# A change to a kernel

A Trainium2 kernel in raw Bass. Each change is traced through the code before it is run; then its result is given, and at the end why.

## The inputs

From the reference program:

~~~python
D_MODEL = 1024
BATCH = 1
SEQ = 128
DEPTH = 2
DEC_BATCH = 1
DEC_SEQ = 512
PAST_LEN = 256
GRID_W = 64
HEAD_DIM = 64
N_Q_HEADS = 8
N_KV_HEADS = 2
GQA_GROUP = N_Q_HEADS // N_KV_HEADS
ATTN_WIDTH = N_Q_HEADS * HEAD_DIM
KV_WIDTH = N_KV_HEADS * HEAD_DIM
CONV_WIDTH = D_MODEL // 2
CONV_K = 3
POOL_WIDTH = D_MODEL // 2
POOL_WINDOWS = (2, 4, 8, 16)
POOL_GROUP = POOL_WIDTH // len(POOL_WINDOWS)
MIX_WIDTH = CONV_WIDTH + ATTN_WIDTH
EVEN_IN = 3 * CONV_WIDTH + ATTN_WIDTH + 2 * KV_WIDTH
ODD_IN = ATTN_WIDTH + 2 * KV_WIDTH + POOL_WIDTH
EVEN_SPLITS = (CONV_WIDTH, 2 * CONV_WIDTH, 3 * CONV_WIDTH, 3 * CONV_WIDTH + ATTN_WIDTH, 3 * CONV_WIDTH + ATTN_WIDTH + KV_WIDTH)
ODD_SPLITS = (ATTN_WIDTH, ATTN_WIDTH + KV_WIDTH, ATTN_WIDTH + 2 * KV_WIDTH)
Q_BLOCK = 128
WINDOW = 128
D_FF = 2816
N_EXPERTS = 8
TOP_K = 2
D_FF_EXPERT = 1024
ROPE_THETA = 10000.0
EPS = 1e-6
N_EVEN = (DEPTH + 1) // 2
N_ODD = DEPTH // 2
kernel_name = 'hybrid_flow_prefix_trunk'
~~~

The reference program's inputs, by name, type and shape:

~~~text
x_prompt: float32 [1, 128, 1024]
x_sample: float32 [1, 512, 1024]
cache_k: float32 [1, 2, 2, 256, 64]
cache_v: float32 [1, 2, 2, 256, 64]
c: float32 [1, 1024]
c_ctx: float32 [1024]
norm1: float32 [2, 1024]
norm2: float32 [2, 1024]
w_mod: float32 [2, 1024, 6144]
b_mod: float32 [2, 6144]
ev_w_in: float32 [1, 1024, 2304]
ev_conv: float32 [1, 3, 512]
ev_q_norm: float32 [1, 64]
ev_k_norm: float32 [1, 64]
ev_w_out: float32 [1, 1024, 1024]
od_w_in: float32 [1, 1024, 1280]
od_q_norm: float32 [1, 64]
od_k_norm: float32 [1, 64]
od_sink: float32 [1, 8]
od_pool_w: float32 [1, 4, 128, 128]
od_pool_scale: float32 [1, 512]
od_w_out: float32 [1, 1024, 1024]
ffn_w1: float32 [1, 1024, 2816]
ffn_w3: float32 [1, 1024, 2816]
ffn_w2: float32 [1, 2816, 1024]
moe_router: float32 [1, 1024, 8]
moe_router_b: float32 [1, 8]
moe_w1: float32 [1, 8, 1024, 1024]
moe_w3: float32 [1, 8, 1024, 1024]
moe_w2: float32 [1, 8, 1024, 1024]
~~~

## The kernel

This version passes the check below. Parts that the changes do not touch are left out, as marked.

~~~python
from contextlib import ExitStack
import concourse.bass as bass
from concourse import mybir
F32 = mybir.dt.float32
F32R = mybir.dt.float32r
I32 = mybir.dt.int32
U32 = mybir.dt.uint32
ALU = mybir.AluOpType
ACT = mybir.ActivationFunctionType
AX = mybir.AxisListType.X
P = 128
D = 1024
KT = D // P
LAT, CTX = 512, 128
TOK = LAT + CTX
TT = TOK // P
HALF = TOK // 2
# ... lines 18 to 21 left out
NMOD = 6 * D // P
SLAB = 256
NE = 8
MOD_FIRST = 16
# ... lines 26 to 37 left out
PADW = 8 + LAT + 16 + CTX + 8
# ... lines 39 to 67 left out
_KEPT = [("bmod", 2 * NMOD), ("norm1", 2 * KT), ("norm2", 2 * KT), ("conv", 12),
         ("pscale", 4), ("gain", 4), ("sink", 8), ("rbias", NE), ("edge", 64), ("ident", P), ("ones", P)]
# ... lines 70 to 95 left out
def attn_tiles(layer, u):
    if u >= CTX_UNITS:
        return [((PAST + LAT) // P, 0, 4, {})]
    out = []
    for t in range((PAST + LAT) // P):
        b = t - PAST // P
        if layer == 0 or b < 0:
            out.append((t, 0, 4, {}))
        else:
# ... lines 105 to 111 stand in the diff
        def sem(name):
            return ctx.enter_context(nc.semaphore(name))
        xT = sb("xT", [P, KT, TOK])
        raw = [sb(f"raw{i}", [P, 8, SLAB]) for i in range(2)]
        w_hi = [sb(f"w_hi{i}", [P, 8, SLAB], F32R) for i in range(2)]
        w_lo = [sb(f"w_lo{i}", [P, 8, SLAB], F32R) for i in range(2)]
        modraw = [sb(f"modraw{i}", [P, D]) for i in range(2)]
        kept = sb("kept", [P, NKEPT])
        modv = sb("modv", [P, 2 * NMOD, 2])
        gainA = sb("gainA", [P, KT, 2])
        scond = sb("scond", [P, 2, D])
        tmpA = sb("tmpA", [P, 2 * PADW])
        tmpB = sb("tmpB", [P, 2 * PADW])
        def kp(name, a=0, n=None):
            at, full = KEPT[name]
            return kept[:, at + a:at + (full if n is None else a + n)]
        def tA(c, n=TOK):
            return tmpA[:, c * PADW:c * PADW + n]
        def tB(c, n=TOK):
            return tmpB[:, c * PADW:c * PADW + n]
        with ExitStack() as r:
            mod_first = [sb("mod_first0", [P, 8, D], F32, r)]
            with ExitStack() as r2:
                mod_first.append(sb("mod_first1", [P, 8, D], F32, r2))
# ... lines 136 to 140 left out
        with ExitStack() as r:
# ... lines 142 to 151 left out
            with ExitStack() as r2:
                tok = sb("tok", [P, TT, D], F32, r2)
                six = sb("six", [P, 6, D], F32, r2)
# ... lines 155 to 165 left out
        with ExitStack() as r:
            raw.append(sb("raw2", [P, 8, SLAB], F32, r))
# ... lines 168 to 171 left out
        with ExitStack() as r:
# ... lines 173 to 180 left out
            spread = sb("spread", [P, 5 * P], F32, r)
# ... lines 182 to 200 left out
        ident, ones = kp("ident"), kp("ones")
        rowmax = sb("rowmax", [P, 2, 4])
        rowmax_r = sb("rowmax_r", [P, 2, 4], F32R)
        item_no = sb("item_no", [P, MAX_ITEMS + 1], I32)
        gslot = sb("gslot", [P, 2])
        from_row = sb("from_row", [P, 2], U32)
        to_row = sb("to_row", [P, 2], U32)
        turn = sb("turn", [P, 1])
# ... lines 209 to 214 stand in the diff
        po, prow = popr[:, 0:512], popr[:, 512:1024]
        mod_prod = popr
        kept_in, x_in, mixer_in, route_in, pool_moved = (sem(n) for n in ("kept_in", "x_in", "mixer_in", "route_in", "pool_moved"))
        slab_in = [sem(f"slab_in{i}") for i in range(3)]
# ... lines 219 to 224 stand in the diff
        tile_free = [sem(f"tile_free{i}") for i in range(2)]
        pm_done, pm_free, po_done, po_free = sem("pm_done"), sem("pm_free"), sem("po_done"), sem("po_free")
        sq_ready, sq_used, scaled, h_hi_done, h_ready = (sem(n) for n in ("sq_ready", "sq_used", "scaled", "h_hi_done", "h_ready"))
        prod_hi, prod_lo = sem("prod_hi"), sem("prod_lo")
        zsq_ready, zsq_used, rstd_ready, rotated, k_hi_done = (sem(n) for n in ("zsq_ready", "zsq_used", "rstd_ready", "rotated", "k_hi_done"))
        pooled, pool_hi, pads_zero = sem("pooled"), sem("pool_hi"), sem("pads_zero")
        pool_step, cached_ready, keys_ready, q_hi_done, q_lo_done, max_ready, max_turned, max_in, sink_in = (sem(n) for n in (
            "pool_step", "cached_ready", "keys_ready", "q_hi_done", "q_lo_done", "max_ready", "max_turned", "max_in", "sink_in"))
        scores_done, exp_done, values_done, inverse_done, out_ready, out_hi_done, out_kept = (sem(n) for n in (
            "scores_done", "exp_done", "values_done", "inverse_done", "out_ready", "out_hi_done", "out_kept"))
        kv_out = sem("kv_out")
        gap_ready, gap_exp, mask_ready, routed = (sem(n) for n in ("gap_ready", "gap_exp", "mask_ready", "routed"))
        eps_set = sem("eps_set")
        onehot_ready, from_found, from_kept, to_kept, dve_step = (
            sem(n) for n in ("onehot_ready", "from_found", "from_kept", "to_kept", "dve_step"))
        rows_in, rows_out, x_out, turned = (sem(n) for n in ("rows_in", "rows_out", "x_out", "turned"))
        slots_set, meta_ready, meta_out, slots_in = (sem(n) for n in ("slots_set", "meta_ready", "meta_out", "slots_in"))
        gates_out, gates_in, gates_ready = (sem(n) for n in ("gates_out", "gates_in", "gates_ready"))
        g_hi_done, out_done, y_kept = (sem(n) for n in ("g_hi_done", "out_done", "y_kept"))
# ... lines 244 to 246 left out
        def banks(pair):
            return pair[:].rearrange("p (h n) -> p h n", h=2)[:, :, 0:HALF]
        pieces = ((0, HALF, 0), (HALF, LAT, 0), (LAT, TOK, 1))
        def at_bank(a, b):
            return slice(a, b) if b <= HALF else slice(512 + a - HALF, 512 + b - HALF)
# ... lines 252 to 255 left out
        def half(n, it=0, step=0):
            return n // 2 + it * (step // 2)
        def taken(eng, t, it=0, step=0):
# ... lines 259 to 270 left out
        def gather_banks(pair):
            return two(pair[:])[:, :, 0:2 * CAP]
        def out_bank(m, sl, n):
            return (popr, pm)[n % 2][0:m, 512 * sl:512 * sl + SLAB]
# ... lines 275 to 298 left out
                unit(u, u + 1 if u + 1 < UNITS else None, 0)
        def head(u, i):
            g = u % 2
            return slice(4 * g, 4 * g + 4) if u >= CTX_UNITS else bass.ds(i + (4 * g + u // 2), 1)
        def key_step(l, u, k=0):
            return STEPS * l + (6 * u + k if u <= CTX_UNITS else 6 * CTX_UNITS + u - CTX_UNITS + k)
# ... lines 305 to 318 stand in the diff
                    sp.wait_ge(w_lo_done, i * 2 + (c - 1))
                    sp.dma_start(raw[c][:], ws_d[bass.ds(i * 2 + c, 1)].rearrange("a p (k n) -> (a p) k n", k=8)
                                 ).then_inc(slab_in[c], 16)
            for c in range(2):
                sp.wait_ge(w_lo_done, S_MOE - 1 + c)
                sp.dma_start(raw[c][:], ws_d[S_MOE + c].rearrange("p (k n) -> p k n", k=8)).then_inc(slab_in[c], 16)
            for t in range(TT):
                taken(sp, T_X + t)
                sp.dma_start(y_d[t * P:(t + 1) * P], six[:, t]).then_inc(x_out, 16)
            for sl in range(2):
                sp.dma_start(y_d[TOK + sl * P:TOK + (sl + 1) * P], six[:, sl]).then_inc(x_out, 16)
            for t in range(TT):
                taken(sp, T_TOK + t)
                sp.dma_start(rows_d[t * P:(t + 1) * P], tok[:, t]).then_inc(rows_out, 16)
            sp.wait_ge(tile_done, T_MOE)
            sp.dma_start(raw[2][:], ws_d[S_MOE + 2].rearrange("p (k n) -> p k n", k=8)).then_inc(slab_in[2], 16)
            sp.wait_ge(meta_out, 16 * 2 * TT)
            sp.dma_start(slots[:], slots_d.rearrange("(p c) n -> p c n", c=COLS)).then_inc(slots_in, 16)
            last_item = items(sp)
            def load(j, c, e):
                sp.wait_ge(w_lo_done, slabs_done(j, c - 3))
                c %= ITEM_SLABS
                sp.dma_start(raw[c % 3][:], ws_d[bass.ds(e * ITEM_SLABS + (S_MOE + c), 1)].rearrange("a p (k n) -> (a p) k n", k=8)
                             ).then_inc(slab_in[c % 3], 16)
            def item(j, last):
                e = sp.value_load(item_no[0:1, bass.ds(j, 1)], min_val=0, max_val=NE - 1)
                for c in range(3, ITEM_SLABS):
                    load(j, c, e)
                if not last:
                    e = sp.value_load(item_no[0:1, bass.ds(j + 1, 1)], min_val=0, max_val=NE - 1)
                    for c in range(ITEM_SLABS, ITEM_SLABS + 3):
                        load(j, c, e)
            each_item(sp, last_item, item)
            sp.wait_ge(x_out, 16 * (TT + 2))
            sp.wait_ge(kv_out, 64)
        @block.gpsimd
        def _(pool):
            def squares(n, kts):
                for kt in kts:
                    pool.wait_ge(sq_ready, KT * n + kt + 1)
                    if n or kt:
                        pool.wait_ge(sq_used, (KT - 1) * n + kt)
                    if kt == 0:
                        ins = nc.gpsimd.tensor_copy(tB(1), tA(0))
# ... lines 363 to 370 stand in the diff
            def alone(ins):
                steps[0] += 1
                ins.then_inc(pool_step, 1)
                pool.wait_ge(pool_step, steps[0])
            def load_mods(a, b):
                with pool.Fori(a, b) as i:
                    for c in range(2):
                        pool.wait_ge(mod_used, i * 4 + 2 * (MOD_FIRST + c - 1))
                        pool.dma_start(modraw[c][:], wmod_d[bass.ds(i * 2 + (MOD_FIRST + c), 1)].rearrange("a p k -> (a p) k")
                                       ).then_inc(mod_in[c], 16)
            def attention(l):
                G = nc.gpsimd
                pool.wait_ge(tile_done, T_ATT[l])
                pool.dma_start(spread[0:10], spread_d).then_inc(spread_in, 16)
# ... lines 385 to 400 left out
                G.tensor_copy(ident_r[:], ident).then_inc(cached_ready, 1)
# ... lines 402 to 413 left out
            for n in range(4):
                load_mods(9 + n, 10 + n)
                squares(1, range(2 * n, min(2 * n + 2, KT - 1)))
            load_mods(13, (2 * NMOD - MOD_FIRST) // 2)
            squares(2, range(KT - 1))
            pool.dma_start(slots_d, slots0_d).then_inc(slots_set, 16)
            pool.wait_ge(mod_kept, 5)
            for x in range(2):
                pool.dma_start(gates_d[x].rearrange("(k p) -> p k", p=P), modv[:, NMOD + 40:NMOD + 48, x],
                               allow_slow_non_contiguous=True).then_inc(gates_out, 16)
            pool.wait_ge(gates_out, 32)
            for x in range(2):
                pool.dma_start(modraw[x][:], gates_d[x:x + 1].to_broadcast([P, D])).then_inc(gates_in, 16)
# ... lines 427 to 429 left out
            squares(3, range(KT - 1))
            pool.wait_ge(tile_done, T_OUT[1] + 8)
            pool.wait_ge(kv_out, 64)
            pool.dma_start(route[:], route_d).then_inc(route_in, 16)
            pool.dma_start(iota[:], iota_d).then_inc(pool_moved, 16)
            def take_turn():
                nc.gpsimd.tensor_tensor(turn[:], ident[:, 0:1], ident[:, 0:1], ALU.mult).then_inc(turned, 1)
            def gather(j):
                for sl, (_, n) in enumerate(SLOT_TILES):
                    pool.indirect_dma_start(rows[0:n, sl], None, rows_d, bass.IndirectOffsetOnAxis(ap=from_row[0:n, sl:sl + 1], axis=0)
                                            ).then_inc(rows_in, 16)
            def item(j, last):
# ... lines 442 to 451 left out
                for sl, (_, n) in enumerate(SLOT_TILES):
                    pool.indirect_dma_start(y_d, bass.IndirectOffsetOnAxis(ap=to_row[0:n, sl:sl + 1], axis=0), y[0:n, sl], None,
                                            compute_op=ALU.add).then_inc(pool_moved, 16)
# ... lines 455 to 461 left out
            for c in range(2):
                for t in range(TT):
                    pool.indirect_dma_start(slots_d, bass.IndirectOffsetOnAxis(ap=slot_no[:, c * TT + t:c * TT + t + 1], axis=0),
# ... lines 465 to 471 left out
        def _(pe):
            mm = nc.tensor.matmul
            def tile_slot(t, it, step):
                if t >= 2 or step:
                    pe.wait_ge(tile_free[t % 2], half(t, it, step))
                return pp[t % 2]
            def three(out, a_hi, a_lo, b_hi, b_lo, first, last, n):
                for x, y, f in ((a_hi, b_hi, first), (a_hi, b_lo, False), (a_lo, b_hi, False)):
                    end = last and x is a_lo
                    for lo, hi in ((0, HALF), (HALF, TOK)) if n == TOK else ((0, n),):
                        ins = mm(out[:, at_bank(lo, hi)], x, y[:, lo:hi], start=f, stop=end)
# ... lines 483 to 501 left out
                        w = (slice(None), kt, slice(c * P, c * P + P))
                        ins = three(out, w_hi[s % 2][w], w_lo[s % 2][w], b_hi[:, kt], b_lo[:, kt], kt == 0, kt == kk - 1, n)
                    ins.then_inc(tile_done, 1)
            def h_written(n):
                return lambda kt: pe.wait_ge(h_ready, KT * n + kt + 1)
# ... lines 507 to 513 stand in the diff
                    if last_tile:
                        pe.wait_ge(sq_ready, KT * (n + 1))
                    for lo, hi in ((0, HALF), (HALF, TOK)):
                        last = mm(pm[:, at_bank(lo, hi)], ones, src[:, lo:hi], start=not last_tile, stop=bool(last_tile))
                last.then_inc(pm_done, 1)
                if n == 3:
                    for t in range(TT):
                        out = tile_slot(T_X + t, 0, 0)
                        for kt in range(KT):
                            last = nc.tensor.transpose(out[:, kt * P:(kt + 1) * P], xT[:, kt, t * P:(t + 1) * P], ident)
# ... lines 524 to 535 left out
            def pool_product(g):
# ... lines 537 to 539 left out
                for a, b, x in pieces:
                    at = a + (8 if x == 0 else CTX0 - LAT)
                    last = mm(pm[:, at_bank(a, b)], mx("poolw", g * P, P), tB((g + 1) % 2, PADW)[:, at:at + b - a],
                              start=True, stop=True)
                last.then_inc(pm_done, 1)
            def qk_norm(l):
# ... lines 546 to 550 left out
                for t in range(TT):
                    last = nc.tensor.transpose(pm[:, t * P:(t + 1) * P], v[:, t * P:(t + 1) * P], ident)
                last.then_inc(pm_done, 1)
                use_pm(M_VAR[l])
                for j in range(5):
                    pe.wait_ge(zsq_ready, 5 * l + j + 1)
                    for lo, hi in ((0, HALF), (HALF, TOK)):
                        last = mm(pm[0:10, at_bank(lo, hi)], mx("heads", 10 * j, 10), tA(j % 2)[:, lo:hi], start=j == 0, stop=j == 4)
                    last.then_inc(zsq_used if j < 4 else pm_done, 1)
                pe.wait_ge(rstd_ready, l + 1)
                pe.wait_ge(spread_in, 16 * (l + 1))
                for j in range(6):
                    use_pm(M_VAR[l] + 1 + j)
                    if j < 5:
                        for lo, hi in ((0, HALF), (HALF, TOK)):
                            last = mm(pm[:, at_bank(lo, hi)], spread[0:10, P * j:P * j + P], tA(0)[0:10, lo:hi], start=True, stop=True)
                        last.then_inc(pm_done, 1)
                    if j:
                        if O_ROT[l] + j - 1:
                            pe.wait_ge(po_free, O_ROT[l] + j - 1)
                        mm(po, mx("rot"), norm_row(j - 1)[:, 0:LAT], start=True, stop=True).then_inc(po_done, 1)
            def attention(l):
# ... lines 573 to 575 left out
                def max_scores(u, b, i):
# ... lines 577 to 579 left out
                    for k0, n, mask in attn_blocks(l, u)[b]:
                        last = mm(out[:, at:at + n], qA[u % 2][:, b * P:(b + 1) * P], keysA[u % 2][:, k0:k0 + n],
                                  start=True, stop=mask is None)
                        if mask is not None:
                            last = mm(out[:, at:at + n], ident_r[:], masks_r[:, mask], start=False, stop=True)
# ... lines 585 to 664 left out
            def routing():
# ... lines 666 to 671 left out
                last.then_inc(pm_done, 1)
# ... lines 673 to 680 left out
                last.then_inc(pm_done, 1)
# ... lines 682 to 691 left out
                last.then_inc(pm_done, 1)
                for t in range(2, TT):
                    token_major(t)
            def experts():
# ... lines 696 to 701 left out
                def gather(j, x, t):
                    out = tile_slot(t, j, ITEM_TILES)
                    for kt in range(4):
                        at = kt // 2 * 512 + kt % 2 * CAP
                        for sl, (s0, n) in enumerate(SLOT_TILES):
                            last = nc.tensor.transpose(out[:, at + s0:at + s0 + n], rows[0:n, sl, (4 * x + kt) * P:(4 * x + kt + 1) * P],
                                                       ident[0:n, 0:n])
# ... lines 709 to 761 left out
        def _(act):
            A = nc.scalar.activation
            def hi(s, it=0, step=0, tstep=0):
                act.wait_ge(slab_in[s % 2], half(s, it, step) * 16 + 16)
                if s >= 2:
                    act.wait_ge(tile_done, it * tstep + tiles_after(s - 2))
                A(w_hi[s % 2][:], raw[s % 2][:], ACT.Copy).then_inc(w_hi_done, 1)
            def squares(n, *kts):
                for kt in kts:
                    if n:
                        taken(act, (T_OUT[0], T_IN[1] - KT, T_OUT[1])[n - 1] + kt)
                    if kt >= 2:
                        act.wait_ge(sq_used, (KT - 1) * n + kt - 1)
                    A(tA(kt % 2), xT[:, kt], ACT.Square, scale=D ** -0.5).then_inc(sq_ready, 1)
            def norm(n):
# ... lines 777 to 788 stand in the diff
                        A(six[:, t], pp[(T_X + t) % 2][:, :], ACT.Copy).then_inc(tile_free[(T_X + t) % 2], 1)
                for kt in range(KT):
                    act.wait_ge(scaled, KT * n + kt + 1)
                    for x, (a, b) in enumerate(((0, LAT), (LAT, TOK))):
                        last = A((h32 if n == 3 else h_hi)[:, kt, a:b], tA(kt % 2)[:, a:b], ACT.Identity, bias=modv[:, NMOD * l + 24 * second + kt, x:x + 1])
                    last.then_inc(h_hi_done, 1)
            def copy_tile(t, dst):
                act.wait_ge(tile_done, t + 1)
                A(two(dst), banks(pp[t % 2]), ACT.Copy).then_inc(tile_free[t % 2], 1)
            def project_in(l):
                s, t = S_IN[l], T_IN[l]
                if l == 1:
                    act.wait_ge(pads_zero, 2)
                    for n in range(2):
                        hi(s + 1)
                        for c in range(2):
# ... lines 805 to 808 left out
                            for a, b, x in pieces:
                                at = a + (8 if x == 0 else CTX0 - LAT)
                                ins = A(tA(c, PADW)[:, at:at + b - a], pp[(t + c) % 2][:, at_bank(a, b)], ACT.Copy)
                            ins.then_inc(tile_free[(t + c) % 2], 1)
                        s, t = s + 1, t + 2
                for n in range(3):
                    hi(s + 1)
# ... lines 816 to 824 left out
                for n in range(2):
                    hi(s + 1)
                    for c in range(2):
                        copy_tile(t + c, tA(c))
                    hi(s + 2)
                    hi(s + 3)
                    for c in range(2):
                        taken(act, t + 4 + c)
                        A(mix_hi[:, 4 + 2 * n + c], tB(c), ACT.Copy).then_inc(prod_hi, 1)
                    s, t = s + 3, t + 6
            def pool_hi_part(g):
                act.wait_ge(pm_done, M_POOL + g + 1)
                A(two(mix_hi[:, 4 + g]), banks(pm), ACT.Copy, scale=kp("pscale", g, 1)).then_inc(pool_hi, 1)
            def qk_norm(l):
                act.wait_ge(pm_done, M_V[l] + 1)
                for g in range(2):
                    rows, _ = unit_rows(g)
                    last = A(vals[g][:, PAST // P:, rows], pm[:, 0:TOK].rearrange("p (t n) -> p t n", n=P)[:, :, rows], ACT.Copy)
                last.then_inc(pm_free, 1)
                def square(j):
                    A(tA(j % 2), norm_row(j), ACT.Square, scale=HD ** -0.5).then_inc(zsq_ready, 1)
# ... lines 846 to 850 left out
                act.wait_ge(pm_done, M_VAR[l] + 1)
                A(two(tA(0))[0:10], banks(pm)[0:10], ACT.Sqrt, bias=eps[0:10]).then_inc(pm_free, 1)
                act.wait_ge(rotated, 5 * l + 1)
                for g in range(2):
                    rows, _ = unit_rows(g)
                    A(keysA[g][rows, PAST:KEYS], k[rows], ACT.Copy).then_inc(k_hi_done, 1)
                    last = A(keysB[g][0:HD, PAST:KEYS], k[rows], ACT.Copy)
                last.then_inc(keys_ready, 1)
                act.dma_start(newk_d[l], k[:, LAT:TOK]).then_inc(kv_out, 16)
                act.dma_start(newv_d[l], v[:, LAT:TOK]).then_inc(kv_out, 16)
            def attention(l):
                act.wait_ge(rotated, 5 * l + 5)
                def q_hi(u, i):
                    for half_rows in (slice(0, HD), slice(HD, P)):
                        A(blocks(qA[u % 2][half_rows]), unit_q(u, i), ACT.Copy).then_inc(q_hi_done, 1)
                def max_row(u, i):
                    act.wait_ge(max_turned, i * 2 + (UNITS * l + u + 1))
                    row = qB[u % 2][HD:HD + 1]
                    A(row, prow[0:1, :], ACT.Copy).then_inc(max_in, 1)
# ... lines 870 to 885 left out
                def unit(u, nu, i):
# ... lines 887 to 895 left out
                    A(att_out(u), po, ACT.Copy).then_inc(po_free, 1)
# ... lines 897 to 899 left out
            def project_out(l):
                hi(S_OUT[l] + 1)
                for n in range(1, 4):
                    if S_OUT[l] + n + 1 < S_MOE:
                        hi(S_OUT[l] + n + 1)
                    squares(2 * l + 1, 2 * n - 2, 2 * n - 1)
            def ffn():
                act.wait_ge(kv_out, 32)
                s, t, p = S_FFN, T_FFN, P_FFN
                for hidden in FFN_PARTS:
                    hi(s + 1)
                    with act.Fori(0, hidden // 2) as i:
                        for c in range(2):
                            act.wait_ge(tile_done, i * 4 + (t + c + 1))
                            A(two(tA(c)), banks(pp[(t + c) % 2]), ACT.Silu).then_inc(tile_free[(t + c) % 2], 1)
                        hi(s + 2, i, 2, 4)
                        for c in range(2):
                            taken(act, t + 2 + c, i, 4)
                            A(fh_hi[:, bass.ds(i * 2 + c, 1)], tB(c).unsqueeze(1), ACT.Copy).then_inc(prod_hi, 1)
                        hi(s + 3, i, 2, 4)
                    s, t, p = s + hidden, t + 2 * hidden, p + hidden
                    for n in range(1, 4):
                        hi(s + n + 1)
                        if hidden == FFN_PARTS[-1]:
                            squares(2, 2 * n - 2, 2 * n - 1)
                    s, t = s + 4, t + 8
            def routing():
                act.wait_ge(pm_done, M_LOGIT + 1)
                A(two(tB(1))[0:NE], banks(pm)[0:NE], ACT.Copy).then_inc(pm_free, 1)
                for t in range(TT):
                    act.wait_ge(tile_done, T_TOK + t + 1)
                    A(tok[:, t], pp[(T_TOK + t) % 2][:, :], ACT.Copy).then_inc(tile_free[(T_TOK + t) % 2], 1)
                act.wait_ge(gap_ready, 1)
                A(rc[:, 4, 0:TT], rc[:, 4, 0:TT], ACT.Exp).then_inc(gap_exp, 1)
            def hi_item(j, c):
                c0 = c % ITEM_SLABS
                before = (28, 28, 0)[c0 % 3]
                act.wait_ge(slab_in[c0 % 3], j * 64 + 16 * (before + c // 3 + 1))
                A(w_hi[c0 % 3][:], raw[c0 % 3][:], ACT.Copy).then_inc(w_hi_done, 1)
            def experts():
                def turned(x, t, j):
                    act.wait_ge(tile_done, j * ITEM_TILES + (t + 1))
                    A(gathered_view(g_hi, x), gather_banks(pp[t % 2]), ACT.Copy).then_inc(g_hi_done, 1)
                def item(j, last):
                    for i in range(4):
# ... lines 945 to 947 left out
                        for m in range(2):
                            act.wait_ge(tile_done, j * ITEM_TILES + (t + m + 1))
                            A(tA(m, CAP), pp[(t + m) % 2][:, 0:CAP], ACT.Silu).then_inc(tile_free[(t + m) % 2], 1)
                        hi_item(j, 2 * i + 3)
                        for m in range(2):
                            act.wait_ge(tile_free[(t + m) % 2], half(t + 2 + m, j, ITEM_TILES) + 1)
                            A(e_hi[:, 2 * i + m], tB(m, CAP), ACT.Copy).then_inc(prod_hi, 1)
# ... lines 955 to 964 left out
                act.wait_ge(tile_done, T_OUT[1] + 8)
                for c in range(2):
                    hi_item(0, c)
                for x in range(2):
                    turned(x, T_MOE + x, 0)
                last_item = items(act)
# ... lines 971 to 978 stand in the diff
            attention(0)
            project_out(0)
            norm(1)
            ffn()
            norm(2)
# ... lines 984 to 991 left out
        def _(dve):
            V = nc.vector
            steps, kept_mods = [0], [0]
            def step(ins):
                steps[0] += 1
                ins.then_inc(dve_step, 1)
                dve.wait_ge(dve_step, steps[0])
            def lo(s, it=0, sstep=0):
# ... lines 1000 to 1011 stand in the diff
                        dve.wait_ge(mod_used, at * 2 + (2 * n + x))
                    V.scalar_tensor_tensor(mod_prod[:], w, 1.0, scond[:, x], ALU.mult, ALU.mult,
                                           accum_out=modv[:, bass.ds(at + n, 1), x:x + 1].rearrange("p a c -> p (a c)")
                                           ).then_inc(mod_used, 1)
            def mods(n0, count, it=0, step=0):
                for c in range(count):
                    n = n0 + c
                    dve.wait_ge(mod_in[n % 2], it * (16 * step // 2) + 16 * ((n - MOD_FIRST) // 2 + 1))
                    dot(modraw[n % 2][:], n, it * step)
            def keep_mods(n0, n):
                kept_mods[0] += 1
                dve.wait_ge(mod_used, 2 * (n0 + n))
                V.tensor_tensor(modv[:, n0:n0 + n], modv[:, n0:n0 + n],
                                kp("bmod", n0, n).unsqueeze(2).to_broadcast([P, n, 2]), ALU.add).then_inc(mod_kept, 1)
                dve.wait_ge(mod_kept, kept_mods[0])
            def norm(n):
                l, second = divmod(n, 2)
                sh = NMOD * l + 24 * second
                step(V.scalar_tensor_tensor(gainA[:], modv[:, sh + 8:sh + 16], 1.0,
                                            kp(("norm1", "norm2")[second], KT * l, KT).unsqueeze(2).to_broadcast([P, KT, 2]),
# ... lines 1032 to 1037 stand in the diff
                    for x, (a, b) in enumerate(((0, LAT), (LAT, TOK))):
                        last = V.scalar_tensor_tensor(tA(kt % 2)[:, a:b], xT[:, kt, a:b], gainA[:, kt, x:x + 1], tB(0)[:, a:b],
                                                      ALU.mult, ALU.mult)
                    last.then_inc(scaled, 1)
                scale(0)
                for kt in range(KT):
# ... lines 1044 to 1048 left out
                    for x, (a, b) in enumerate(((0, LAT), (LAT, TOK))):
                        last = V.scalar_tensor_tensor(h_lo[:, kt, a:b], tA(kt % 2)[:, a:b], modv[:, sh + kt, x:x + 1],
                                                      h_hi[:, kt, a:b].bitcast(F32), ALU.add, ALU.subtract)
                    last.then_inc(h_ready, 1)
            def conv(n):
                s, t = S_IN[0] + 3 + 3 * n, T_IN[0] + 6 + 6 * n
                m = 22 + 5 * n
                lo(s + 1)
                mods(m, 2)
                lo(s + 2)
                mods(m + 2, 1)
                for c in range(2):
                    taken(dve, t + c)
                    dve.wait_ge(tile_done, t + 2 + c + 1)
                    V.tensor_tensor(two(tB(c)), banks(pp[(t + c) % 2]), two(tA(c)), ALU.mult).then_inc(tile_free[(t + c) % 2], 1)
                lo(s + 3)
                mods(m + 3, 2)
                for c in range(2):
                    u, y, g = tB(c), tA(c), 2 * n + c
                    taken(dve, t + 2 + c)
                    w = [kp("conv", 4 * x + g, 1) for x in range(3)]
                    step(V.tensor_scalar(y, u, w[1], None, ALU.mult))
                    for a, b in ((0, LAT), (LAT, TOK)):
                        step(V.scalar_tensor_tensor(y[:, a + 1:b], u[:, a:b - 1], w[0], y[:, a + 1:b], ALU.mult, ALU.add))
                        step(V.scalar_tensor_tensor(y[:, a:b - 1], u[:, a + 1:b], w[2], y[:, a:b - 1], ALU.mult, ALU.add))
                    dve.wait_ge(tile_done, t + 4 + c + 1)
                    V.tensor_tensor(two(tB(c)), banks(pp[(t + c) % 2]), two(y), ALU.mult).then_inc(tile_free[(t + c) % 2], 1)
# ... lines 1076 to 1079 left out
            def pool_tile(g):
                x, w = tA(g % 2, PADW), 2 << g
                if g:
                    dve.wait_ge(pm_done, M_POOL + g)
                taken(dve, T_IN[1] + g)
                src, r, lo_, hi_ = x, 0, 0, PADW
                for m in range(g + 1):
# ... lines 1087 to 1089 left out
                    step(V.tensor_tensor(dst[:, lo_:hi_], src[:, lo_ - a:hi_ - a], src[:, lo_ + b:hi_ + b], ALU.add))
                    src = dst
                for x0, n in ((8, LAT), (CTX0, CTX)):
                    for side, at in enumerate((x0, x0 + n - 8)):
                        step(V.tensor_tensor(src[:, at:at + 8], src[:, at:at + 8], kp("edge", 16 * g + 8 * side, 8), ALU.mult))
# ... lines 1095 to 1097 left out
            def pool_lo(g):
                dve.wait_ge(pool_hi, g + 1)
                V.scalar_tensor_tensor(two(mix_lo[:, 4 + g]), banks(pm), kp("pscale", g, 1), two(mix_hi[:, 4 + g].bitcast(F32)),
                                       ALU.mult, ALU.subtract).then_inc(pm_free, 1)
            def project_in(l):
                if l == 0:
                    for n in range(3):
                        lo(S_IN[l] + n + 1)
                        mods(MOD_FIRST + 2 * n, 2)
# ... lines 1107 to 1110 left out
                V.memset(tA(0, PADW), 0.0).then_inc(pads_zero, 1)
                V.memset(tA(1, PADW), 0.0).then_inc(pads_zero, 1)
# ... lines 1113 to 1120 left out
            def qk_norm(l):
                dve.wait_ge(mixer_in, 16)
                dve.wait_ge(pm_free, M_VAR[l] + 1)
                V.reciprocal(tA(0)[0:10], tA(0)[0:10]).then_inc(rstd_ready, 1)
                for j in range(6):
                    if j < 5:
                        z = norm_row(j)
                        dve.wait_ge(pm_done, M_VAR[l] + 2 + j)
                        V.scalar_tensor_tensor(two(z), two(z), kp("gain", 2 * l + (j == 0), 1), banks(pm), ALU.mult, ALU.mult
                                               ).then_inc(pm_free, 1)
                    if j:
# ... lines 1132 to 1137 left out
                        V.tensor_tensor(z[:, 0:LAT], z[:, 0:LAT], r[:, 0:LAT], ALU.add).then_inc(rotated, 1)
# ... lines 1139 to 1143 left out
            def attention(l):
# ... lines 1145 to 1150 left out
                def maxima(u, i):
                    for b in range(4):
# ... lines 1153 to 1155 left out
                        V.tensor_reduce(rowmax[:, u % 2, b:b + 1], pp[t % 2][:, 0:n], AX, ALU.max).then_inc(tile_free[t % 2], 1)
# ... lines 1157 to 1167 left out
                def out(u, i):
                    rows, others = unit_rows(u)
                    dve.wait_ge(po_free, i * 2 + (O_ATT[l] + u + 1))
                    V.reciprocal(spread[rows, 0:512], att_out(u)[others]).then_inc(inverse_done, 1)
                    dve.wait_ge(inverse_done, i * 2 + (UNITS * l + u + 1))
                    V.tensor_tensor(att_out(u)[rows], att_out(u)[rows], spread[rows, 0:512], ALU.mult).then_inc(out_ready, 1)
# ... lines 1174 to 1203 left out
            def ffn():
                s, t, p, m = S_FFN, T_FFN, P_FFN, 40
                for part, hidden in enumerate(FFN_PARTS):
                    spare = 1 if part == 0 else 2
                    with dve.Fori(0, hidden // 2) as i:
# ... lines 1209 to 1212 left out
                        for c in range(2):
                            taken(dve, t + c, i, 4)
                            dve.wait_ge(tile_done, i * 4 + (t + 2 + c + 1))
                            V.tensor_tensor(two(tB(c)), banks(pp[(t + c) % 2]), two(tA(c)), ALU.mult).then_inc(tile_free[(t + c) % 2], 1)
                        for c in range(2):
                            dve.wait_ge(prod_hi, i * 2 + (p + c + 1))
                            at = (slice(None), bass.ds(i * 2 + c, 1))
                            V.tensor_tensor(fh_lo[at], tB(c).unsqueeze(1), fh_hi[at].bitcast(F32), ALU.subtract).then_inc(prod_lo, 1)
# ... lines 1221 to 1230 left out
            def routing():
# ... lines 1232 to 1250 left out
                dve.wait_ge(pm_done, M_TURN + 1)
# ... lines 1252 to 1263 left out
                V.tensor_tensor(row(11), row(2), row(3), ALU.add).then_inc(mask_ready, 1)
                dve.wait_ge(mask_ready, 1)
                dve.wait_ge(pm_done, M_RANK + 1)
# ... lines 1267 to 1299 left out
                step(V.tensor_reduce(rt[:, 9], big, AX, ALU.add))
                step(V.scalar_tensor_tensor(rt[:, 9], rank, float(COLS), rt[:, 9], ALU.mult, ALU.add))
                step(V.tensor_tensor(rt[:, 0:2], rt[:, 2:4], every(rt[:, 9], 2), ALU.mult))
                step(V.tensor_reduce(rc[:, 3, 0:2 * TT], rt[:, 0:2].rearrange("p c (t e) -> p (c t) e", e=NE), AX, ALU.add))
                V.tensor_copy(slot_no[:], rc[:, 3, 0:2 * TT])
                dve.wait_ge(gap_exp, 1)
                step(V.tensor_scalar(col(2), col(4), 1.0, None, ALU.add))
                step(V.reciprocal(col(0), col(2)))
                V.tensor_copy(meta[:, 0, :, 2:3], col(0).unsqueeze(2))
                V.tensor_tensor(meta[:, 1, :, 2:3], col(4).unsqueeze(2), col(0).unsqueeze(2), ALU.mult).then_inc(meta_ready, 1)
            def experts():
                def lo_item(j, c):
                    b = c % ITEM_SLABS % 3
                    dve.wait_ge(w_hi_done, slabs_done(j, c))
                    V.tensor_tensor(w_lo[b][:], raw[b][:], w_hi[b][:].bitcast(F32), ALU.subtract).then_inc(w_lo_done, 1)
                def keep_from(j):
                    V.tensor_copy(from_row[:].unsqueeze(2), slots[:, bass.ds(j * 2, 2), 0:1].bitcast(U32)).then_inc(from_kept, 1)
                def keep_to(j):
                    dve.wait_ge(pool_moved, j * 32 + 16)
                    V.tensor_copy(to_row[:].unsqueeze(2), slots[:, bass.ds(j * 2, 2), 1:2].bitcast(U32))
                    V.tensor_copy(gslot[:].unsqueeze(2), slots[:, bass.ds(j * 2, 2), 2:3])
                    for sl, (_, m) in enumerate(SLOT_TILES):
                        last = V.scalar_tensor_tensor(gate_rows[0:m, sl], modraw[1][0:m],
                                                      slots[0:m, bass.ds(j * 2 + sl, 1), 3:4].rearrange("p a b -> p (a b)"),
                                                      modraw[0][0:m], ALU.mult, ALU.add)
# ... lines 1325 to 1331 left out
                def turned(x, t, j):
                    dve.wait_ge(g_hi_done, j * 2 + (x + 1 + (2 if t >= T_W13 else 0)))
                    V.tensor_tensor(gathered_view(g_lo, x), gather_banks(pp[t % 2]), gathered_view(g_hi, x).bitcast(F32), ALU.subtract
                                    ).then_inc(tile_free[t % 2], 1)
                def item(j, last):
                    for i in range(4):
# ... lines 1338 to 1341 left out
                        for m in range(2):
                            dve.wait_ge(tile_free[(t + m) % 2], half(t + m, j, ITEM_TILES) + 1)
                            dve.wait_ge(tile_done, j * ITEM_TILES + (t + 2 + m + 1))
                            V.tensor_tensor(tB(m, CAP), pp[(t + m) % 2][:, 0:CAP], tA(m, CAP), ALU.mult
# ... lines 1346 to 1363 left out
                    turned(x, T_MOE + x, 0)
                dve.wait_ge(gates_ready, 1)
                dve.wait_ge(x_out, 16 * (TT + 2))
                last_item = items(dve)
                each_item(dve, last_item, item)
            V.memset(eps[:], EPS).then_inc(eps_set, 1)
# ... lines 1370 to 1376 stand in the diff
            qk_norm(0)
            attention(0)
            project_out(0)
            keep_mods(32, 8)
            norm(1)
            ffn()
            keep_mods(48, 48)
# ... lines 1384 to 1391 left out
def shape_constants():
# ... lines 1393 to 1403 left out
    spread = np.zeros((10, 5, P), f)
    for j in range(5):
        for h in range(2):
            heads[h * HD:(h + 1) * HD, j, 2 * j + h] = 1
            spread[2 * j + h, j, h * HD:(h + 1) * HD] = 1
# ... lines 1409 to 1412 left out
    ang = np.stack([rows[:, None] * inv, cols[:, None] * inv], axis=1)
    per = np.concatenate([ang[:, 0], ang[:, 0], ang[:, 1], ang[:, 1]], axis=1).T
    per = np.concatenate([per, per], axis=0)
    edge = np.ones((4, 2, 8), f)
# ... lines 1417 to 1425 left out
    wide = {
        "ident": eye, "ones": np.ones((P, P)), "rot": rot, "heads": heads.reshape(P, -1),  "upper": (a < b),
        "mprev": np.where(b >= a, 0, NEG), "mnext": np.where(b <= a, 0, NEG),
        "cos": np.cos(per), "sin": np.sin(per), "edge": edge.reshape(-1), "iota": 1 + np.arange(CAP),
        "desc": NE - np.arange(NE), "thr": CAP * (1 + cand % MORE), "cand": cand // MORE, "steps": STEPS_OF_RANK, "base": base.reshape(-1),
        "lower": (cand[None, :] < cand[:, None]).reshape(-1), "jidx": np.repeat(np.arange(MAX_MORE), NMORE), "first": np.arange(NE),
        "ctx": np.arange(TT) >= LAT // P,
    }
    out = {n: np.broadcast_to(np.asarray(v, f), (P, np.asarray(v).shape[-1])) for n, v in wide.items()}
    out["spread"] = spread.reshape(10, -1)
    tok = (np.arange(TT)[None, :] * P + np.arange(P)[:, None]).astype(f)
    out["tok"] = np.stack([tok, np.ones_like(tok)], axis=2).reshape(P, -1)
    empty = np.zeros((P, MAX_ITEMS, 2, 4), np.uint32)
    empty[:, :, :, 1] = TOK + np.arange(2)[None, None, :] * P + np.arange(P)[:, None, None]
    out["slots0"] = empty.reshape(-1, 4).view(f)
    return out
def lay_out(x):
# ... lines 1443 to 1445 left out
    def columns(a):
        return np.ascontiguousarray(a.reshape(-1, P).T)
    def slabs(w, order=None):
        kk, n = w.shape
        w = w.reshape(kk // P, P, n // SLAB, SLAB).transpose(2, 1, 0, 3)
        out = np.zeros((n // SLAB, P, 8, SLAB), f)
        out[:, :, :kk // P] = w
        return out.reshape(n // SLAB, P, 8 * SLAB)
    heads = np.arange(512).reshape(2, 4, HD).transpose(1, 0, 2).reshape(-1)
# ... lines 1455 to 1467 left out
        parts.append(slabs(w2[at:at + hidden * P]))
        at += hidden * P
    parts += [slabs(od[:, 768:1280]), slabs(od[:, heads]), slabs(od[:, 512:768])]
    parts.append(slabs(np.concatenate([oo[heads], oo[512:]])))
    for e in range(NE):
        a, b = slabs(x["moe_w1"][0, e]), slabs(x["moe_w3"][0, e])
# ... lines 1474 to 1480 stand in the diff
        return np.concatenate([a[0], a[0]])[:, None]
    def rows(a):
        return np.broadcast_to(a.reshape(1, -1), (P, a.size))
    kc = x["cache_k"][0].transpose(0, 1, 3, 2).reshape(2, P, PAST).transpose(1, 0, 2).reshape(P, -1)
    vc = x["cache_v"][0].transpose(0, 2, 1, 3).reshape(2, 2, P, P).transpose(2, 0, 1, 3).reshape(P, -1)
    data = {
        "bmod": columns(x["b_mod"]), "norm1": columns(x["norm1"]), "norm2": columns(x["norm2"]),
        "conv": columns(x["ev_conv"][0]), "pscale": columns(x["od_pool_scale"]),
        "gain": np.concatenate([gain(x[n]) for n in ("ev_q_norm", "ev_k_norm", "od_q_norm", "od_k_norm")], axis=1),
        "sink": rows(x["od_sink"]), "rbias": rows(x["moe_router_b"]), "kc": kc, "vc": vc,
        "poolw": x["od_pool_w"][0].transpose(1, 0, 2).reshape(P, -1),
        "router": x["moe_router"][0].reshape(KT, P, NE).transpose(1, 0, 2).reshape(P, -1),
    }
    data.update(consts)
# ... lines 1495 to 1501 stand in the diff
    from concourse.bass_utils import run_bass_kernel_spmd
    given = {n: np.asarray(a) for n, a in inputs.items()}
    nc = bacc.Bacc("TRN2", target_bir_lowering=False, num_devices=1)
    arrays, args = {}, []
    for name, a in lay_out(given).items():
# ... lines 1507 to 1509 left out
    for name, shape in (("out_y", (TOK + 2 * P, D)), ("out_k", (2, P, CTX)), ("out_v", (2, P, CTX))):
        args.append(nc.dram_tensor(name, shape, F32, kind="ExternalOutput").ap())
    for name, n in (("token_rows", (TOK, D)), ("slot_table", (P * COLS, 4)), ("gate_rows", (2, D))):
        args.append(nc.dram_tensor(name, n, F32, kind="Internal").ap())
    build(nc, *args)
    got = run_bass_kernel_spmd(nc, [arrays], core_ids=[0]).results[0]
    y = got["out_y"][:TOK]
    new_k, new_v = (got[n].reshape(1, 2, 2, HD, CTX).transpose(0, 1, 2, 4, 3) for n in ("out_k", "out_v"))
    return (np.ascontiguousarray(y[None, LAT:]), np.ascontiguousarray(y[None, :LAT]),
            np.ascontiguousarray(new_k), np.ascontiguousarray(new_v))
~~~

## The check

Each version is built for the chip and then run in the instruction-level simulator with its race detector on. The run must end, and the outputs must be finite and agree with the reference within bounds. A version can fail by a data race, a semaphore race, a deadlock, NaN or inf, wrong values, a read of memory that it has not written, or a refusal by the build. The simulator fills memory that was never written with NaN and refuses most reads of bytes that still belong to an earlier tile. The race detector takes semaphore waits and drains, with what follows from them, as order. Queue order serves between TensorE's matmuls and transposes, except in the row-tile case below; on another engine it does not order a compute instruction's write after an earlier compute instruction's read, whatever the distance. It also counts as data races, when nothing orders them, two engines on one PSUM bank and 32-partition quadrant, reads included; two matmuls from different row tiles of one tiling mode into one bank and quadrant; and two Pool instructions in which different Q7 cores both read or both write the same 16 partitions, the cores being counted from each operand's start partition. A wait on an engine's compute instruction covers its earlier compute instructions. Most reads of SBUF or PSUM bytes last written under another tensor's name are refused, padding included.

## Change 1, to the kernel above

~~~diff
--- before.py
+++ after.py
@@ -105,7 +105,7 @@
             masks = {b + o: m for o, m in ((-1, 0), (1, 1)) if 0 <= b + o < 4}
             out.append((t, max(b - 1, 0), min(b + 2, 4), masks))
     return out
-def build(nc, xT_d, kept_d, mixer_d, route_d, iota_d, slots0_d, cond_d, spread_d, wmod_d, ws_d, y_d, newk_d, newv_d, rows_d, slots_d, gates_d):
+def build(nc, xT_d, kept_d, mixer_d, route_d, iota_d, slots0_d, cond_d, condT_d, wsh_d, spread_d, wmod_d, ws_d, y_d, newk_d, newv_d, rows_d, slots_d, gates_d):
     with ExitStack() as ctx:
         def sb(name, shape, dt=F32, scope=ctx):
             return scope.enter_context(nc.sbuf_tensor(name, shape, dt))
@@ -209,6 +209,7 @@
         sink8 = sb("sink8", [P, 8])
         sinkcur = sb("sinkcur", [P, 2, 4])
         eps = sb("eps", [P, 1])
+        condT = sb("condT", [P, KT, 2])
         pp = [ctx.enter_context(nc.psum_tensor(f"pp{i}", [P, 1024], F32)) for i in range(2)]
         pm = ctx.enter_context(nc.psum_tensor("pm", [P, 1024], F32))
         popr = ctx.enter_context(nc.psum_tensor("popr", [P, 1024], F32))
@@ -219,6 +220,8 @@
         mod_in = [sem(f"mod_in{i}") for i in range(2)]
         w_hi_done, w_lo_done = sem("w_hi_done"), sem("w_lo_done")
         mod_first_in = [sem(f"mod_first_in{i}") for i in range(4)]
+        sh_in = [sem(f"sh_in{i}") for i in range(4)]
+        condT_ready, sh_done, sh_row, sh_turned = (sem(n) for n in ("condT_ready", "sh_done", "sh_row", "sh_turned"))
         spread_in, cond_in, cond_ready, mod_used, mod_kept = (sem(n) for n in (
             "spread_in", "cond_in", "cond_ready", "mod_used", "mod_kept"))
         tile_done = sem("tile_done")
@@ -305,14 +308,17 @@
         @block.sync
         def _(sp):
             sp.dma_start(kept[:], kept_d).then_inc(kept_in, 16)
+            sp.dma_start(condT[:], condT_d).then_inc(cond_in, 16)
             sp.dma_start(scond[:], cond_d).then_inc(cond_in, 16)
             for b in range(4):
-                sp.dma_start(mod_first[b // 2][:, 4 * (b % 2):4 * (b % 2) + 4], wmod_d[4 * b:4 * b + 4].rearrange("t p k -> p t k")
+                sp.dma_start(mod_first[0][:, 2 * b:2 * b + 2], wmod_d[KT + 2 * b:KT + 2 * b + 2].rearrange("t p k -> p t k")
                              ).then_inc(mod_first_in[b], 16)
-                if b == 1:
-                    sp.dma_start(xT[:], xT_d).then_inc(x_in, 16)
-            for c in range(2):
-                sp.dma_start(raw[c][:], ws_d[c].rearrange("p (k n) -> p k n", k=8)).then_inc(slab_in[c], 16)
+            for b in range(2):
+                sp.dma_start(xT[:, 4 * b:4 * b + 4], xT_d[:, 4 * b:4 * b + 4]).then_inc(x_in, 16)
+            sp.dma_start(raw[0][:], ws_d[0].rearrange("p (k n) -> p k n", k=8)).then_inc(slab_in[0], 16)
+            for b in range(4):
+                sp.dma_start(mod_first[1][:, 2 * b:2 * b + 2], wsh_d[:, 2 * b:2 * b + 2]).then_inc(sh_in[b], 16)
+            sp.dma_start(raw[1][:], ws_d[1].rearrange("p (k n) -> p k n", k=8)).then_inc(slab_in[1], 16)
             sp.dma_start(mixer[:], mixer_d).then_inc(mixer_in, 16)
             with sp.Fori(1, S_MOE // 2) as i:
                 for c in range(2):
@@ -363,8 +369,7 @@
                     else:
                         ins = nc.gpsimd.tensor_tensor(tB(1), tB(1), tA(kt % 2), ALU.add)
                     ins.then_inc(sq_used, 1)
-            squares(0, range(KT - 1))
-            pool.wait_ge(mod_first_in[3], 16)
+            pool.wait_ge(sh_in[3], 16)
             for c in range(2):
                 pool.dma_start(modraw[c][:], wmod_d[MOD_FIRST + c]).then_inc(mod_in[c], 16)
             steps = [0]
@@ -507,7 +512,27 @@
             def use_pm(m):
                 if not (isinstance(m, int) and m == 0):
                     pe.wait_ge(pm_free, m)
+            def first_shift():
+                pe.wait_ge(condT_ready, 1)
+                for kt in range(KT):
+                    pe.wait_ge(sh_in[kt // 2], 16)
+                    for c in range(2):
+                        last = mm(pp[0][0:2, 512 * c:512 * c + 512], condT[:, kt], mod_first[1][:, kt, 512 * c:512 * c + 512],
+                                  start=kt == 0, stop=kt == KT - 1)
+                last.then_inc(sh_done, 1)
+                pe.wait_ge(sh_row, 1)
+                for d in range(KT):
+                    last = nc.tensor.transpose(pp[1][:, 2 * d:2 * d + 2], tmpA[0:2, d * P:(d + 1) * P], ident[0:2, 0:2])
+                last.then_inc(sh_turned, 1)
             def norm(n):
+                if n == 0:
+                    for kt in range(KT):
+                        pe.wait_ge(sq_ready, kt + 1)
+                        for lo, hi in ((0, HALF), (HALF, TOK)):
+                            last = mm(pm[:, at_bank(lo, hi)], ones, tA(kt % 2)[:, lo:hi], start=kt == 0, stop=kt == KT - 1)
+                        last.then_inc(sq_used if kt < KT - 1 else pm_done, 1)
+                    first_shift()
+                    return
                 use_pm(M_NORM[n])
                 pe.wait_ge(sq_used, (KT - 1) * (n + 1))
                 for last_tile, src in enumerate((tB(1), tA(1))):
@@ -777,12 +802,16 @@
                 l, second = divmod(n, 2)
                 if n == 0:
                     act.wait_ge(x_in, 16)
-                    squares(n, *range(6))
+                    squares(n, *range(4))
+                    act.wait_ge(x_in, 32)
+                    squares(n, 4, 5)
                 squares(n, 6, 7)
                 act.wait_ge(pm_done, M_NORM[n] + 1)
                 A(two(tB(0)), banks(pm), ACT.Sqrt, bias=eps[:]).then_inc(pm_free, 1)
                 if n == 0:
                     hi(0)
+                    act.wait_ge(sh_done, 1)
+                    A(tmpA[0:2, 0:D], pp[0][0:2], ACT.Copy).then_inc(sh_row, 1)
                 if n == 3:
                     for t in range(TT):
                         act.wait_ge(tile_done, T_X + t + 1)
@@ -971,8 +1000,10 @@
                 each_item(act, last_item, item)
             act.wait_ge(eps_set, 1)
             act.wait_ge(kept_in, 16)
-            act.wait_ge(cond_in, 16)
-            A(scond[:], scond[:], ACT.Silu).then_inc(cond_ready, 1)
+            act.wait_ge(cond_in, 32)
+            for x in range(2):
+                A(scond[:, x], scond[:, x], ACT.Silu).then_inc(cond_ready, 1)
+            A(condT[:], condT[:], ACT.Silu).then_inc(condT_ready, 1)
             norm(0)
             project_in(0)
             qk_norm(0)
@@ -1000,12 +1031,12 @@
                 dve.wait_ge(w_hi_done, it * sstep + (s + 1))
                 V.tensor_tensor(w_lo[s % 2][:], raw[s % 2][:], w_hi[s % 2][:].bitcast(F32), ALU.subtract).then_inc(w_lo_done, 1)
             def first_mods():
-                dve.wait_ge(cond_ready, 1)
-                for n in range(MOD_FIRST):
-                    if n % 4 == 0:
-                        dve.wait_ge(mod_first_in[n // 4], 16)
-                    dot(mod_first[n // 8][:, n % 8], n, 0)
-                lo(0)
+                V.memset(modv[:, 0:KT], 0.0).then_inc(mod_used, 2 * KT)
+                dve.wait_ge(cond_ready, 2)
+                for n in range(KT):
+                    if n % 2 == 0:
+                        dve.wait_ge(mod_first_in[n // 2], 16)
+                    dot(mod_first[0][:, n], KT + n, 0)
             def dot(w, n, at):
                 for x in range(2):
                     if n or x:
@@ -1032,6 +1063,11 @@
                                             ALU.add, ALU.mult))
                 dve.wait_ge(pm_free, M_NORM[n] + 1)
                 step(V.reciprocal(tB(0), tB(0)))
+                if n == 0:
+                    lo(0)
+                    dve.wait_ge(sh_turned, 1)
+                    step(V.tensor_tensor(modv[:, 0:KT], pp[1][:, 0:2 * KT].rearrange("p (d x) -> p d x", x=2),
+                                         kp("bmod", 0, KT).unsqueeze(2).to_broadcast([P, KT, 2]), ALU.add))
                 def scale(kt):
                     if kt >= 2:
                         dve.wait_ge(h_hi_done if n == 3 else h_ready, KT * n + kt - 1)
@@ -1370,7 +1406,7 @@
             dve.wait_ge(kept_in, 16)
             step(V.tensor_scalar(sink8[:], kp("sink"), 1 / SCALE, None, ALU.mult))
             first_mods()
-            keep_mods(0, MOD_FIRST)
+            keep_mods(KT, KT)
             norm(0)
             project_in(0)
             keep_mods(16, 16)
@@ -1474,7 +1510,10 @@
         parts += [np.stack([a, b], axis=1).reshape(8, P, -1), slabs(x["moe_w2"][0, e])]
     ws = np.concatenate(parts)
     wmod = x["w_mod"].transpose(0, 2, 1).reshape(2 * NMOD, P, D)
-    cond = np.broadcast_to(np.stack([x["c"][0], x["c_ctx"]]), (P, 2, D))
+    pair = np.stack([x["c"][0], x["c_ctx"]])
+    cond = np.broadcast_to(pair, (P, 2, D))
+    condT = pair.reshape(2, KT, P).transpose(2, 1, 0)
+    wsh = x["w_mod"][0, :, 0:D].reshape(KT, P, D).transpose(1, 0, 2)
     tokens = np.concatenate([x["x_sample"][0], x["x_prompt"][0]])
     xT = tokens.T.reshape(KT, P, TOK).transpose(1, 0, 2)
     def gain(a):
@@ -1495,7 +1534,7 @@
     def pack(table):
         return np.concatenate([data[n] for n, _ in table], axis=1)
     return {"xT": xT, "kept": pack(_KEPT), "mixer": pack(_MIXER), "route": pack(_ROUTE), "iota": data["iota"],
-            "slots0": data["slots0"], "cond": cond, "spread": data["spread"], "wmod": wmod, "ws": ws}
+            "slots0": data["slots0"], "cond": cond, "condT": condT, "wsh": wsh, "spread": data["spread"], "wmod": wmod, "ws": ws}
 def kernel(**inputs):
     import numpy as np
     import concourse.bacc as bacc
~~~

### Trace

1. Diff, in order.
- `build` gains `condT_d, wsh_d`.
- New SBUF `condT` [128, 8, 2], 64 bytes per partition.
- New semaphores `sh_in[0..3]`, `condT_ready`, `sh_done`, `sh_row`, `sh_turned`.
- SP: `condT` and `scond` both on `cond_in`. `mod_first[0]` takes rows 8..15 of `wmod` in four DMAs, and `mod_first[1]` takes `wsh` in four. `xT` is loaded by two DMAs, both on `x_in`.
- Pool: `squares(0, ...)` goes, and the wait becomes `sh_in[3]`.
- PE: `first_shift` on `pp[0]`, `pp[1]`, `tmpA`; for n == 0 the norm sums in `pm` directly.
- ACT: `x_in` waits of 16 and then 32, a copy of `pp[0]` into `tmpA`, and split Silu.
- DVE: memset of `modv[:, 0:8]` with `mod_used` +16, dots for 8..15, `lo(0)` moved, bias add from `pp[1]`, `keep_mods(KT, KT)`.
- Host: `condT`, `wsh`.

2. Host layout. `condT = pair.reshape(2, KT, P).transpose(2, 1, 0)` gives [p, kt, x] with feature kt*128+p. `wsh` gives [p, kt, d] with the same feature index. The product over kt is therefore cond·W for columns 0..1023, the shift. The returned dict places `condT`, `wsh` after `cond`, matching `build`. The values agree.

3. `mod_used` count. The memset gives 16. `dot(mod_first[0][:, n], KT + n, 0)` for n=0, x=0 waits 16, and n=7, x=1 waits 2*15+1=31. The total becomes 32. `keep_mods(8, 8)` waits 2*16=32, so both sides meet. Later `mods(MOD_FIRST, ...)` starts at 32 as before. `mod_kept` still gets one increment there. The Trainium skill gives compute semaphores steps of 1; nothing printed shows the builder refusing 16 here.

4. `sq_used` and the tA buffers, n == 0. PE waits `sq_ready` 1..8 and increments `sq_used` for kt 0..6, then `pm_done` at kt 7. ACT at kt=2 waits `sq_used` ≥ 1 (tile 0 read), at kt=5 waits 4 (tile 3 read), at kt=7 waits 6 (tile 5 read). Total 7. Pool's norm 1 waits `(KT - 1) * 1 + 0` = 7 before its own first increment, so the two incrementers stay in order. PE norm 1 waits 14, which Pool's seven complete. `tB(1)` loses its norm-0 writer and its norm-0 reader together.

5. Does `tmpA[0:2, 0:D]` overwrite live squares? It spans columns 0..1023 of 1344, covering tA(0) and part of tA(1). ACT has passed `act.wait_ge(pm_done, M_NORM[n] + 1)`, so every PE read of tA is complete. PE transposes wait `sh_row`; DVE's `scale(0)` writes tA(0) only after `sh_turned`. Ordered on both sides.

6. PSUM. `pp[0][0:2, 512c:512c+512]` puts each group in its own bank, with start at kt=0 and stop at kt=7. ACT reads after `sh_done`, while PE stands at `sh_row`. The transposes take [2,128] with a [2,2] identity into `pp[1][:, 2d:2d+2]`, columns 0..15, all 128 partitions. DVE reads after `sh_turned`. Can the first tile collide with that DVE read? `h_written` needs `h_ready`, which DVE raises after `step` has completed the read. Tile 0 in `pp[0]` follows `sh_row`. The norm sums in `pm` are apart from `popr`, where DVE's dots write. No bank conflict.

7. Legality and first writers. Matmul operands are F32 in SBUF, K=128, M=2, N=512, one bank out. `condT` is filled by DMA and Silu'd before `condT_ready`; `mod_first[1]` by `sh_in[kt // 2]`, slabs 0..7 in pairs. `cond_in` waits 32, the whole total of its two DMAs, so no partial count is used. The DVE add has one PSUM tensor operand and one in `kept`.

8. Cyclic waits? ACT: Sqrt, `hi(0)`, `sh_done`, copy, `sh_row`. DVE: `pm_free`, reciprocal, `lo(0)` on `w_hi_done` ≥ 1, then `sh_turned`. PE: norm sums, `sh_done`, `sh_row`, `sh_turned`. SP's loads up to the mixer wait for nothing. The chain closes without a cycle. `mod_first[1]` reuse is in left-out lines; the printed `h_hi` and `h_lo` writes come after `scaled`, hence after PE's reads.

9. `x_in`. SP issues, back to back without a wait:
`for b in range(2): sp.dma_start(xT[:, 4 * b:4 * b + 4], ...).then_inc(x_in, 16)`.
ACT does `act.wait_ge(x_in, 16)`, `squares(n, *range(4))`, `act.wait_ge(x_in, 32)`. Is value 16 proof that the first DMA landed? Each DMA posts its 16 as separate +1 writes from up to 16 engines. The Trainium skill's DMA page says completion is not FIFO per issuing engine, and that with two DMAs in flight on one semaphore, a wait for the first one's count can be filled by the second's increments. For example, 10 from b=0 and 6 from b=1 make 16 while part of `xT[:, 0:4]` is missing. Nothing between the two issues waits for the first.

10. Does any other line order b=0 before the read? `kept_in`, `cond_in` and `eps_set` concern other transfers, and the condition Silus touch only `scond` and `condT`. The wait for 32 comes after the four reads. So the wait at 16 is meetable by different increments. The neighbouring loads show the contrast: `mod_first_in[b]` and `sh_in[b]` have a semaphore each, and repeated `slab_in` loads are held back by `w_lo_done`.

11. Weighing. The arithmetic, counts, banks and buffer hand-offs close. The partial wait on `x_in` with two DMAs in flight does not, and it stands in the program on every schedule, at the first square of norm 0. The unordered read of `xT[:, 0:4]` is its consequence, but the ambiguous wait is the primary fault. Forecast: the race detector reports a semaphore race on `x_in`.

Verdict before the run: it fails with a semaphore race (chance of passing: 8 in 100).

### Result

The version failed with a semaphore race.

~~~text
SemaphoreRace: Activation (I-6472) waits for semaphore $101 x_in >= 16, which can be met by SP (I-59) (incremented it to 16) and also by SP (I-60) (incremented it to 32): on hardware the wait may pass after either.
~~~

## Trying a fix

Step 9 found this fault: SP (I-59) and SP (I-60) are the two `xT` loads, and Activation (I-6472) is the wait `x_in >= 16`. A repair has to count each half on its own semaphore; serialising the loads would lose the split.

~~~diff
--- before.py
+++ after.py
@@ -223,4 +223,5 @@
         sh_in = [sem(f"sh_in{i}") for i in range(4)]
         condT_ready, sh_done, sh_row, sh_turned = (sem(n) for n in ("condT_ready", "sh_done", "sh_row", "sh_turned"))
+        x_first = sem("x_first")
         spread_in, cond_in, cond_ready, mod_used, mod_kept = (sem(n) for n in (
             "spread_in", "cond_in", "cond_ready", "mod_used", "mod_kept"))
@@ -315,5 +316,5 @@
                              ).then_inc(mod_first_in[b], 16)
             for b in range(2):
-                sp.dma_start(xT[:, 4 * b:4 * b + 4], xT_d[:, 4 * b:4 * b + 4]).then_inc(x_in, 16)
+                sp.dma_start(xT[:, 4 * b:4 * b + 4], xT_d[:, 4 * b:4 * b + 4]).then_inc((x_first, x_in)[b], 16)
             sp.dma_start(raw[0][:], ws_d[0].rearrange("p (k n) -> p k n", k=8)).then_inc(slab_in[0], 16)
             for b in range(4):
@@ -802,7 +803,7 @@
                 l, second = divmod(n, 2)
                 if n == 0:
+                    act.wait_ge(x_first, 16)
+                    squares(n, *range(4))
                     act.wait_ge(x_in, 16)
-                    squares(n, *range(4))
-                    act.wait_ge(x_in, 32)
                     squares(n, 4, 5)
                 squares(n, 6, 7)
~~~

Each wait for 16 now needs the whole count of one DMA, so neither half can be taken for the other, and `cond_in` is already waited for at its full 32. The patch costs one more semaphore. What remains is a second fault hidden by the first, for instance in the left-out reuse of the `mod_first` bytes or in the increment of 16 on `mod_used`; the printed hand-offs around both look ordered, so a pass is likely. Chance of passing: 83 in 100.

The patched version passed the check.

The run confirms that `x_in` shared by two loads was the only fault the check stops at; the patched version was not run on a chip. The patch cures it: each 16 is now the full count of one load. No order is added and both loads stay in flight together; one semaphore is the cost. "A repair has to count each half on its own semaphore" is too strict: waiting for 32 before the first square, or issuing the second load only after the first one's 16 has arrived, would cure the race too. Serialising would lose the overlap of the loads, not the split.

## Why change 1 failed

The Trainium skill's DMA page gives the rule: two DMAs in flight on one semaphore can fill each other's count, so a wait for less than their total does not prove of either one that it has landed. Before the change one DMA loaded all of `xT`, and its 16 was the whole total. On a chip `squares` could read parts of `xT[:, 0:4]` that have not landed. Not run.

The trace in hindsight. The forecast was right. Step 9 decided it, and step 10 found no other line that orders the first half before its reads. Step 10 wrongly counts `eps_set` among the transfers: a DVE memset raises it, which changes nothing in the conclusion. Recounted: `mod_used` is 16 from the memset plus 16 from eight dots of two increments each, 32, as `keep_mods(KT, KT)` waits; `sq_used` is 7 after norm 0; `tmpA[0:2, 0:D]` ends inside tA(1), which starts at 672. The patched version keeps these lines, so its pass settles for the check the doubts on the 16-step memset increment, on `pp` and on the wait cycle. The reuse of `mod_first[1]` in step 8 rested partly on left-out lines; the pass covers it in the check only.

To carry over. When one DMA is split into several on one semaphore, check each wait for less than their total: unless the later DMA's increments are ordered after that wait, or after the increments that it counts, the parts waited for need a semaphore apart from the later ones, or the wait has to ask for the whole total.
